# A change to a kernel

A Trainium2 kernel in Tile. Each change is traced through the code before it is run; then its result is given, and at the end why.

## The inputs

From the reference program:

~~~python
D_MODEL = 1024
BATCH = 1
SEQ = 1024
DEPTH = 1
DEC_BATCH = 1
DEC_SEQ = 256
PAST_LEN = 128
N_MIXERS = 2
CONV_WIDTH = 3
MLSTM_HEADS = 8
QK_DIM = D_MODEL // (2 * MLSTM_HEADS)
V_DIM = D_MODEL // MLSTM_HEADS
QK_W = MLSTM_HEADS * QK_DIM
MLSTM_PROJ = 2 * QK_W + 2 * D_MODEL + 4 * MLSTM_HEADS
CHUNK = 128
D_FF = -(-8 * D_MODEL // (3 * 256)) * 256
EPS = 1e-6
kernel_name = "hybrid_conv_mlstm_bidir_encoder"
_drawn_inputs = setup_inputs
def setup_inputs(seed: int = 0) -> dict:
    key = jax.random.key(seed)
    ks = jax.random.split(key, 16)
    n_conv = (DEPTH + N_MIXERS - 1) // N_MIXERS
    n_ml = DEPTH // N_MIXERS
    H = MLSTM_HEADS
    nrm = lambda k, s, scale: jax.random.normal(k, s, jnp.float32) * scale
    gb = jax.random.normal(ks[7], (n_ml, 4 * H), jnp.float32)
    gate_offset = jnp.concatenate([jnp.zeros((H,)), 3.0 * jnp.ones((H,)),
                                   jnp.zeros((H,)), 3.0 * jnp.ones((H,))]).astype(jnp.float32)
    return {
        "x_prompt": nrm(ks[0], (BATCH, SEQ, D_MODEL), 1.0),
        "x_sample": nrm(ks[1], (DEC_BATCH, DEC_SEQ, D_MODEL), 1.0),
        "norms": 1.0 + nrm(ks[2], (DEPTH, 4, D_MODEL), 0.05),
        "conv_w_in": nrm(ks[3], (n_conv, D_MODEL, 3 * D_MODEL), D_MODEL ** -0.5),
        "conv_w": nrm(ks[4], (n_conv, CONV_WIDTH, D_MODEL), CONV_WIDTH ** -0.5),
        "conv_w_out": nrm(ks[5], (n_conv, D_MODEL, D_MODEL), D_MODEL ** -0.5),
        "mlstm_w_in": nrm(ks[6], (n_ml, D_MODEL, MLSTM_PROJ), D_MODEL ** -0.5),
        "mlstm_b_gate": gate_offset + 0.3 * gb,
        "mlstm_norm": 1.0 + nrm(ks[8], (n_ml, D_MODEL), 0.05),
        "mlstm_w_out": nrm(ks[9], (n_ml, D_MODEL, D_MODEL), D_MODEL ** -0.5),
        "ffn_w_in": nrm(ks[10], (DEPTH, D_MODEL, 2 * D_FF), D_MODEL ** -0.5),
        "ffn_w_out": nrm(ks[11], (DEPTH, D_FF, D_MODEL), D_FF ** -0.5),
    }
def setup_inputs(seed=0):
    import zlib
    import numpy as np
    out = dict(_drawn_inputs(seed))
    spreads = {}
    factors = {}
    for name, (base, spread) in spreads.items():
        noise = np.random.default_rng([zlib.crc32(name.encode()), seed]).standard_normal(out[name].shape)
        drawn = base * np.exp(spread * noise) if base else spread * noise
        out[name] = __import__('jax').numpy.asarray(drawn.astype(out[name].dtype))
    for name, factor in factors.items():
        out[name] = (out[name] * factor).astype(out[name].dtype)
    return out
~~~

## The kernel

This version passes the check below.

~~~python
from contextlib import ExitStack
import concourse.bass as bass
import concourse.tile as tile
from concourse import mybir
from concourse._compat import with_exitstack
from concourse.masks import make_identity
F32 = mybir.dt.float32
F32R = mybir.dt.float32r
AF = mybir.ActivationFunctionType
ALU = mybir.AluOpType
P = 128
D = 1024
KD = D // P
H = D // 2
SEQ_P, SEQ_S = 1024, 256
T = SEQ_P + SEQ_S
NT = T // P
F = 2816
KF = F // P
EPS = 1e-6
CH = [(0, 512), (512, 512), (1024, 256)]
GROUPS = [[2 * j, 2 * j + 1] for j in range(9)] + [[18, 19, 20, 21]]
@with_exitstack
def encoder_kernel(ctx: ExitStack, tc: tile.TileContext, xT, x, g0T, gB, cwT, w1, w2, w3, w4, out_p, out_s):
    nc = tc.nc
    PS = bass.MemoryType.PSUM
    const = ctx.enter_context(tc.tile_pool(name="const", bufs=1))
    tmp = ctx.enter_context(tc.tile_pool(name="tmp", bufs=3))
    raws = ctx.enter_context(tc.tile_pool(name="raws", bufs=2))
    ring = ctx.enter_context(tc.tile_pool(name="ring", bufs=3))
    big = ctx.enter_context(tc.tile_pool(name="big", bufs=1))
    ps = ctx.enter_context(tc.tile_pool(name="ps", bufs=8, space=PS))
    dram = ctx.enter_context(tc.tile_pool(name="dram", bufs=1, space=bass.MemoryType.DRAM))
    g0 = const.tile([P, KD], F32, tag="g0", name="g0")
    nc.scalar.dma_start(g0, g0T)
    cw = const.tile([P, 3, KD], F32, tag="cw", name="cw")
    nc.scalar.dma_start(cw, cwT)
    ident = const.tile([P, P], F32, tag="ident", name="ident")
    make_identity(nc, ident)
    nhalf = const.tile([P, 4], F32, tag="nhalf", name="nhalf")
    nc.vector.memset(nhalf, -0.5)
    x1d = dram.tile([NT, P, D], F32, tag="x1d", name="x1d")
    def f32(ap):
        return ap.bitcast(F32)
    def split(hi, lo, src):
        nc.scalar.activation(hi, src, AF.Copy)
        nc.vector.tensor_tensor(out=lo, in0=src, in1=f32(hi), op=ALU.subtract)
    def new_ps(name):
        return ps.tile([P, 512], F32, tag="mm", name=name)
    order = []
    for d in range(KD):
        order += [("w1", s * KD + d) for s in (1, 2, 0)]
    order += [("w2", k) for k in range(KD)]
    for f in range(KF):
        order += [("w3", f), ("w3", KF + f)]
        for grp in GROUPS:
            if f == min(grp[-1] + 1, KF - 1):
                order += [("w4", k) for k in grp]
    pos = {key: i for i, key in enumerate(order)}
    srcs = {"w1": w1, "w2": w2, "w3": w3, "w4": w4}
    raw_tiles, w_tiles, home = {}, {}, {}
    state = {"raw": 0, "split": 0}
    def load_raw(i, pieces=1):
        kind, a = order[i]
        r = raws.tile([P, D], F32, tag="raw", name=f"raw{i}")
        raw_tiles[i] = r
        n = D // pieces
        for p in range(pieces):
            nc.sync.dma_start(r[:, p * n : (p + 1) * n], srcs[kind][a][:, p * n : (p + 1) * n])
            yield
    def ensure(i, pieces=1):
        i = min(i, len(order) - 1)
        while state["raw"] <= min(i + 1, len(order) - 1):
            for _ in load_raw(state["raw"]):
                pass
            state["raw"] += 1
        while state["split"] <= i:
            s = state["split"]
            if order[s] in home:
                hi, lo = home[order[s]](s)
            else:
                hi = ring.tile([P, D], F32R, tag="wh", name=f"wh{s}")
                lo = ring.tile([P, D], F32R, tag="wl", name=f"wl{s}")
            r = raw_tiles.pop(s)
            n = D // pieces
            for p in range(pieces):
                sl = slice(p * n, (p + 1) * n)
                split(hi[:, sl], lo[:, sl], r[:, sl])
            w_tiles[s] = (hi, lo)
            state["split"] += 1
    def mm_feat(outs, wt, xs):
        hi, lo = wt
        for k in range(KD):
            sl = slice(k * P, (k + 1) * P)
            for j, (w, part) in enumerate(((hi, 0), (hi, 1), (lo, 0))):
                for o, c, n in outs:
                    nc.tensor.matmul(
                        o[:, :n], w[:, sl], xs(c, k, part),
                        start=k == 0 and j == 0, stop=k == KD - 1 and j == 2,
                    )
    def mm_tok(outs, xs, wts):
        for k, (hi, lo) in enumerate(wts):
            for j, (part, w) in enumerate(((0, hi), (0, lo), (1, hi))):
                for h, o in enumerate(outs):
                    nc.tensor.matmul(
                        o, xs(k, part), w[:, h * H : (h + 1) * H],
                        start=k == 0 and j == 0, stop=k == len(wts) - 1 and j == 2,
                    )
    def rstd(dst, sums, n):
        nc.vector.tensor_scalar(out=dst, in0=sums, scalar1=1.0 / D, scalar2=EPS, op0=ALU.mult, op1=ALU.add)
        nc.gpsimd.tensor_tensor(out=dst, in0=dst, in1=nhalf[:, :n], op=ALU.pow)
    def small(n, name):
        return tmp.tile([P, 4], F32, tag="small", name=name, bufs=8)[:, :n]
    def bigtile(c, part, dt, name):
        return big.tile([P, KD, CH[c][1]], dt, tag=f"b{part}{c}", name=name)
    z = {}
    with tc.tile_pool(name="ph1", bufs=1) as ph:
        ones = ph.tile([P, P], F32, tag="ones", name="ones")
        nc.vector.memset(ones, 1.0)
        UW = T + 4
        u = ph.tile([P, UW], F32, tag="u", name="u")
        for col in (0, SEQ_P + 1, SEQ_P + 2, UW - 1):
            nc.vector.memset(u[:, col : col + 1], 0.0)
        r1 = ph.tile([P, T], F32, tag="r1", name="r1")
        r2 = ph.tile([P, T], F32, tag="r2", name="r2")
        def u_off(t):
            return 1 + t if t < SEQ_P else 3 + t
        xts, h1 = [], []
        def load_x(c, k0, k1):
            t0, n = CH[c]
            if k0 == 0:
                xts.append(bigtile(c, "h", F32, f"xt{c}"))
            nc.sync.dma_start(xts[c][:, k0:k1], xT[k0:k1, :, t0 : t0 + n].rearrange("k p t -> p k t"))
        first = load_raw(0, 2)
        next(first)
        load_x(0, 0, 1)
        load_x(0, 1, 2)
        next(first, None)
        load_x(0, 2, 4)
        load_x(0, 4, 6)
        load_x(0, 6, 8)
        next(first, None)
        state["raw"] = 1
        def split_x(c):
            n = CH[c][1]
            hh = ph.tile([P, KD, n], F32R, tag=f"hh{c}", name=f"hh{c}")
            hl = ph.tile([P, KD, n], F32R, tag=f"hl{c}", name=f"hl{c}")
            h1.append((hh, hl))
            for k in range(KD):
                s = g0[:, k : k + 1]
                nc.scalar.activation(hh[:, k], xts[c][:, k], AF.Copy, scale=s)
                nc.vector.scalar_tensor_tensor(
                    out=hl[:, k], in0=xts[c][:, k], scalar=s, in1=f32(hh[:, k]),
                    op0=ALU.mult, op1=ALU.subtract,
                )
        sums = {}
        def sumsq_x(c):
            n = CH[c][1]
            sq = bigtile(c, "l", F32, f"sq{c}")
            sums[c] = sq[:, 0]
            for k in range(KD):
                nc.scalar.activation(sq[:, k], xts[c][:, k], AF.Square)
                if k:
                    nc.vector.tensor_tensor(out=sq[:, 0], in0=sq[:, 0], in1=sq[:, k], op=ALU.add)
        dgs = {}
        def stats_a(c):
            q = CH[c][1] // P
            st = new_ps(f"st{c}")
            for i in range(q):
                nc.tensor.matmul(
                    st[:, i : i + 1], sums[c][:, i * P : (i + 1) * P], ones[:, 0:1], start=True, stop=True
                )
            r = small(q, f"rx{c}")
            rstd(r, st[:, :q], q)
            dg = tmp.tile([P, 512], F32, tag="tb", name=f"dg{c}")
            for i in range(q):
                nc.vector.tensor_scalar(
                    out=dg[:, i * P : (i + 1) * P], in0=ident, scalar1=r[:, i : i + 1], scalar2=None,
                    op0=ALU.mult,
                )
            dgs[c] = dg
        def stats_b(c):
            t0, n = CH[c]
            bc = new_ps(f"bc{c}")
            nc.tensor.matmul(bc[:, :n], ones, dgs[c][:, :n], start=True, stop=True)
            a = r1[:, t0 : t0 + n]
            nc.scalar.activation(a, bc[:, :n], AF.Copy)
            nc.scalar.activation(r2[:, t0 : t0 + n], bc[:, :n], AF.Square)
        hx = lambda c, k, part: h1[c][part][:, k, :]
        pt, tb, cs = {}, {}, {}
        def mm1(d, s, chunks):
            outs = []
            for c in chunks:
                pt[s, c] = new_ps(f"p{s}{d}_{c}")
                outs.append((pt[s, c], c, CH[c][1]))
            mm_feat(outs, w_tiles[pos["w1", s * KD + d]], hx)
        def evac_c(d, c):
            t0, n = CH[c]
            cs[c] = tmp.tile([P, 512], F32, tag="ta", name=f"cs{d}_{c}")
            nc.vector.tensor_tensor(
                out=cs[c][:, :n], in0=pt[1, c][:, :n], in1=r2[:, t0 : t0 + n], op=ALU.mult
            )
        def evac_v(d, c):
            t0, n = CH[c]
            uo = u_off(t0)
            nc.vector.tensor_tensor(
                out=u[:, uo : uo + n], in0=cs[c][:, :n], in1=pt[2, c][:, :n], op=ALU.mult
            )
        def conv(d, c):
            t0, n = CH[c]
            uo = u_off(t0) - 1
            tb[c] = tmp.tile([P, 512], F32, tag="tb", name=f"tb{d}_{c}")
            t = tb[c][:, :n]
            nc.scalar.activation(t, u[:, uo : uo + n], AF.Copy, scale=cw[:, 0, d : d + 1])
            for j in (1, 2):
                nc.vector.scalar_tensor_tensor(
                    out=t, in0=u[:, uo + j : uo + j + n], scalar=cw[:, j, d : d + 1], in1=t,
                    op0=ALU.mult, op1=ALU.add,
                )
            nc.vector.tensor_tensor(out=t, in0=t, in1=r1[:, t0 : t0 + n], op=ALU.mult)
        def evac_b(d, c):
            n = CH[c][1]
            if c not in z:
                z[c] = tuple(bigtile(c, part, F32R, f"z{part}{c}") for part in "hl")
            zt = tmp.tile([P, 512], F32, tag="ta", name=f"zt{d}_{c}")
            nc.vector.tensor_tensor(out=zt[:, :n], in0=tb[c][:, :n], in1=pt[0, c][:, :n], op=ALU.mult)
            split(z[c][0][:, d], z[c][1][:, d], zt[:, :n])
        ensure(0, 2)
        split_x(0)
        ensure(1)
        load_x(1, 0, 4)
        load_x(1, 4, 8)
        mm1(0, 1, [0])
        sumsq_x(0)
        ensure(2)
        mm1(0, 2, [0])
        load_x(2, 0, 8)
        split_x(1)
        stats_a(0)
        mm1(0, 0, [0])
        stats_b(0)
        sumsq_x(1)
        evac_c(0, 0)
        evac_v(0, 0)
        mm1(0, 1, [1])
        split_x(2)
        stats_a(1)
        mm1(0, 2, [1])
        stats_b(1)
        sumsq_x(2)
        evac_c(0, 1)
        evac_v(0, 1)
        mm1(0, 0, [1])
        stats_a(2)
        mm1(0, 1, [2])
        stats_b(2)
        ensure(3)
        evac_c(0, 2)
        mm1(0, 2, [2])
        evac_v(0, 2)
        mm1(0, 0, [2])
        ensure(4)
        for c in range(3):
            conv(0, c)
            evac_b(0, c)
        for d in range(1, KD):
            for s in (1, 2, 0):
                ensure(pos["w1", s * KD + d] + 2)
                mm1(d, s, range(3))
                for c in range(3):
                    {1: evac_c, 2: evac_v, 0: evac_b}[s](d, c)
                if s == 2:
                    for c in range(3):
                        conv(d, c)
    h2 = {}
    with tc.tile_pool(name="ph2", bufs=1) as ph:
        for k in range(3, KD):
            home["w2", k] = lambda s: (
                ph.tile([P, D], F32R, tag=f"w2h{s}", name=f"w2h{s}"),
                ph.tile([P, D], F32R, tag=f"w2l{s}", name=f"w2l{s}"),
            )
        gb = []
        for i in (0, 1):
            gb.append(ph.tile([P, D], F32, tag=f"gb{i}", name=f"gb{i}"))
            nc.sync.dma_start(gb[i], gB[i].partition_broadcast(P))
        hts = {}
        def sumsq(parts, name):
            acc = small(2, name)
            for h, src in enumerate(parts):
                junk = tmp.tile([P, 512], F32, tag="ta", name=f"j_{name}_{h}")
                nc.scalar.activation(junk, src, AF.Square, accum_out=acc[:, h : h + 1])
            tot = small(1, name + "t")
            nc.vector.tensor_tensor(out=tot, in0=acc[:, 0:1], in1=acc[:, 1:2], op=ALU.add)
            rstd(tot, tot, 1)
            return tot
        def halves(ap):
            return [ap[:, :H], ap[:, H:]]
        def transposes(i):
            c = min(i // 4, 2)
            if c not in h2:
                h2[c] = tuple(bigtile(c, part, F32R, f"h2{part}{c}") for part in "hl")
            t0 = i * P - CH[c][0]
            for q in range(2):
                o = new_ps(f"tr{i}_{q}")
                for k in range(4):
                    nc.tensor.transpose(
                        o[:, k * P : (k + 1) * P], hts[i][:, (4 * q + k) * P : (4 * q + k + 1) * P], ident
                    )
                ov = o.rearrange("p (k t) -> p k t", k=4)
                split(
                    h2[c][0][:, 4 * q : 4 * q + 4, t0 : t0 + P],
                    h2[c][1][:, 4 * q : 4 * q + 4, t0 : t0 + P],
                    ov,
                )
        w2t = []
        for i in range(NT):
            c = min(i // 4, 2)
            t0 = i * P - CH[c][0]
            if i == 0:
                ensure(pos["w2", KD - 1])
                w2t = [w_tiles[pos["w2", k]] for k in range(KD)]
            xt = ph.tile([P, D], F32, tag="xt", name=f"x{i}", bufs=2)
            nc.sync.dma_start(xt, x[i])
            o = [new_ps(f"mx{i}_{h}") for h in range(2)]
            mm_tok(o, lambda k, part: z[c][part][:, k, t0 : t0 + P], w2t)
            r = sumsq(o, f"n1_{i}")
            x1 = ph.tile([P, D], F32, tag="x1", name=f"x1_{i}", bufs=2)
            for h in range(2):
                sl = slice(h * H, (h + 1) * H)
                nc.vector.scalar_tensor_tensor(
                    out=x1[:, sl], in0=o[h], scalar=r, in1=gb[0][:, sl], op0=ALU.mult, op1=ALU.mult
                )
            nc.vector.tensor_tensor(out=x1, in0=x1, in1=xt, op=ALU.add)
            nc.sync.dma_start(x1d[i], x1)
            r = sumsq(halves(x1), f"n2_{i}")
            hts[i] = ph.tile([P, D], F32, tag="ht", name=f"ht{i}", bufs=2)
            nc.vector.scalar_tensor_tensor(
                out=hts[i], in0=x1, scalar=r, in1=gb[1], op0=ALU.mult, op1=ALU.mult
            )
            if i:
                transposes(i - 1)
            if i == NT - 1:
                ensure(pos["w3", KF] + 1)
        xs2 = lambda c, k, part: h2[c][part][:, k, :]
        ig, iu = pos["w3", 0], pos["w3", KF]
        outs0 = {(s, c): new_ps(f"f0{s}_{c}") for s in (0, 1) for c in (0, 1)}
        mm_feat([(outs0[0, c], c, 512) for c in (0, 1)], w_tiles[ig], xs2)
        transposes(NT - 1)
        mm_feat([(outs0[1, c], c, 512) for c in (0, 1)], w_tiles[iu], xs2)
        for s in (0, 1):
            outs0[s, 2] = new_ps(f"f0{s}_2")
            mm_feat([(outs0[s, 2], 2, 256)], w_tiles[(ig, iu)[s]], xs2)
    with tc.tile_pool(name="ph3", bufs=1) as ph:
        yacc = [ph.tile([P, D], F32, tag=f"y{i}", name=f"y{i}") for i in range(NT)]
        acts = {}
        for k in range(KF - 2):
            home["w4", k] = lambda s: (
                ph.tile([P, D], F32R, tag="w4h", name=f"w4h{s}", bufs=2),
                ph.tile([P, D], F32R, tag="w4l", name=f"w4l{s}", bufs=2),
            )
        def act_evac(f, outs):
            ah = ph.tile([P, T], F32R, tag="ah", name=f"ah{f}", bufs=4)
            al = ph.tile([P, T], F32R, tag="al", name=f"al{f}", bufs=4)
            acts[f] = (ah, al)
            for c, (t0, n) in enumerate(CH):
                sl = tmp.tile([P, 512], F32, tag="ta", name=f"sl{f}_{c}")
                nc.scalar.activation(sl[:, :n], outs[0, c][:, :n], AF.Silu)
                a = tmp.tile([P, 512], F32, tag="tb", name=f"a{f}_{c}")
                nc.vector.tensor_tensor(out=a[:, :n], in0=sl[:, :n], in1=outs[1, c][:, :n], op=ALU.mult)
                split(ah[:, t0 : t0 + n], al[:, t0 : t0 + n], a[:, :n])
        def ffn_in(f):
            outs = {}
            for s in (0, 1):
                i = pos["w3", s * KF + f]
                ensure(i + 2)
                for c in range(3):
                    outs[s, c] = new_ps(f"f{f}{s}_{c}")
                mm_feat([(outs[s, c], c, CH[c][1]) for c in range(3)], w_tiles[i], xs2)
            act_evac(f, outs)
        def ffn_out(grp):
            last = grp[-1] == KF - 1
            ensure(pos["w4", grp[-1]] + 2)
            wts = [w_tiles[pos["w4", k]] for k in grp]
            if last:
                g3 = raws.tile([P, D], F32, tag="raw", name="g3")
                nc.sync.dma_start(g3, gB[2].partition_broadcast(P))
            for i in range(NT):
                o = [new_ps(f"o{grp[0]}_{i}_{h}") for h in range(2)]
                mm_tok(o, lambda k, part: acts[grp[k]][part][:, i * P : (i + 1) * P], wts)
                y = yacc[i]
                for h in range(2):
                    sl = slice(h * H, (h + 1) * H)
                    if grp[0] == 0:
                        nc.scalar.activation(y[:, sl], o[h], AF.Copy)
                    else:
                        nc.vector.tensor_tensor(out=y[:, sl], in0=y[:, sl], in1=o[h], op=ALU.add)
                if last:
                    r = sumsq(halves(y), f"n3_{i}")
                    xr = raws.tile([P, D], F32, tag="raw", name=f"xr{i}")
                    nc.sync.dma_start(xr, x1d[i])
                    dst = out_p[i] if i < SEQ_P // P else out_s[i - SEQ_P // P]
                    for h in range(2):
                        sl = slice(h * H, (h + 1) * H)
                        nc.vector.scalar_tensor_tensor(
                            out=y[:, sl], in0=y[:, sl], scalar=r, in1=g3[:, sl], op0=ALU.mult, op1=ALU.mult
                        )
                        nc.vector.tensor_tensor(out=y[:, sl], in0=y[:, sl], in1=xr[:, sl], op=ALU.add)
                        nc.sync.dma_start(dst[:, sl], y[:, sl])
        act_evac(0, outs0)
        for f in range(1, KF):
            ffn_in(f)
            for grp in GROUPS:
                if f == min(grp[-1] + 1, KF - 1):
                    ffn_out(grp)
def kernel(
    x_prompt, x_sample, norms, conv_w_in, conv_w, conv_w_out,
    mlstm_w_in, mlstm_b_gate, mlstm_norm, mlstm_w_out, ffn_w_in, ffn_w_out,
):
    import numpy as np
    import concourse.bacc as bacc
    from concourse.bass_utils import run_bass_kernel_spmd
    a = np.ascontiguousarray
    def tiled(w, nm):
        return a(np.asarray(w).reshape(KD, P, nm, P).transpose(2, 1, 0, 3).reshape(nm, P, D))
    x = np.concatenate([np.asarray(x_prompt)[0], np.asarray(x_sample)[0]], axis=0)
    nr = np.asarray(norms)[0]
    ins = {
        "xT": a(x.T.reshape(KD, P, T)),
        "x": a(x.reshape(NT, P, D)),
        "g0T": a(nr[0].reshape(KD, P).T),
        "gB": a(nr[1:4]),
        "cwT": a(np.asarray(conv_w)[0].reshape(3, KD, P).transpose(2, 0, 1)),
        "w1": tiled(conv_w_in[0], 3 * KD),
        "w2": a(np.asarray(conv_w_out)[0].reshape(KD, P, D)),
        "w3": tiled(ffn_w_in[0], 2 * KF),
        "w4": a(np.asarray(ffn_w_out)[0].reshape(KF, P, D)),
    }
    outs = {"out_p": (SEQ_P // P, P, D), "out_s": (SEQ_S // P, P, D)}
    nc = bacc.Bacc("TRN2", target_bir_lowering=False, num_devices=1, dynamic_dma_scratch_size=1024)
    args = [nc.dram_tensor(k, v.shape, F32, kind="ExternalInput").ap() for k, v in ins.items()]
    args += [nc.dram_tensor(k, s, F32, kind="ExternalOutput").ap() for k, s in outs.items()]
    with tile.TileContext(nc) as tc:
        encoder_kernel(tc, *args)
    r = run_bass_kernel_spmd(nc, [ins], core_ids=[0])
    got = r.results[0]
    return (
        got["out_p"].reshape(1, SEQ_P, D),
        got["out_s"].reshape(1, SEQ_S, D),
    )
~~~

## The check

Each version is built for the chip and then run in the instruction-level simulator with its race detector on. The run must end, and the outputs must be finite and agree with the reference within bounds. A version can fail by a data race, a semaphore race, a deadlock, NaN or inf, wrong values, a read of memory that it has not written, or a refusal by the build. The simulator fills memory that was never written with NaN and refuses most reads of bytes that still belong to an earlier tile. Tile gives a tile its slot at its first write; tiles of one tag take their slots in the order in which the code first writes them, while other ready work may be reordered; a deadlock over slots is found when the kernel is built. The race detector takes semaphore waits and drains, with what follows from them, as order. Queue order serves between TensorE's matmuls and transposes, except in the row-tile case below; on another engine it does not order a compute instruction's write after an earlier compute instruction's read, whatever the distance. It also counts as data races, when nothing orders them, two engines on one PSUM bank and 32-partition quadrant, reads included; two matmuls from different row tiles of one tiling mode into one bank and quadrant; and two Pool instructions in which different Q7 cores both read or both write the same 16 partitions, the cores being counted from each operand's start partition. A wait on an engine's compute instruction covers its earlier compute instructions. Most reads of SBUF or PSUM bytes last written under another tensor's name are refused, padding included.

## Change 1, to the kernel above

~~~diff
--- before.py
+++ after.py
@@ -31,14 +31,15 @@
     big = ctx.enter_context(tc.tile_pool(name="big", bufs=1))
     ps = ctx.enter_context(tc.tile_pool(name="ps", bufs=8, space=PS))
     dram = ctx.enter_context(tc.tile_pool(name="dram", bufs=1, space=bass.MemoryType.DRAM))
+    nhalf = const.tile([P, 4], F32, tag="nhalf", name="nhalf")
+    nc.vector.memset(nhalf, -0.5)
     g0 = const.tile([P, KD], F32, tag="g0", name="g0")
     nc.scalar.dma_start(g0, g0T)
+    warm = const.tile([P, 4], F32, tag="warm", name="warm")
+    nc.scalar.activation(warm, nhalf, AF.Copy)
     cw = const.tile([P, 3, KD], F32, tag="cw", name="cw")
-    nc.scalar.dma_start(cw, cwT)
     ident = const.tile([P, P], F32, tag="ident", name="ident")
     make_identity(nc, ident)
-    nhalf = const.tile([P, 4], F32, tag="nhalf", name="nhalf")
-    nc.vector.memset(nhalf, -0.5)
     x1d = dram.tile([NT, P, D], F32, tag="x1d", name="x1d")
     def f32(ap):
         return ap.bitcast(F32)
@@ -60,19 +61,14 @@
     srcs = {"w1": w1, "w2": w2, "w3": w3, "w4": w4}
     raw_tiles, w_tiles, home = {}, {}, {}
     state = {"raw": 0, "split": 0}
-    def load_raw(i, pieces=1):
+    def load_raw(i):
         kind, a = order[i]
-        r = raws.tile([P, D], F32, tag="raw", name=f"raw{i}")
-        raw_tiles[i] = r
-        n = D // pieces
-        for p in range(pieces):
-            nc.sync.dma_start(r[:, p * n : (p + 1) * n], srcs[kind][a][:, p * n : (p + 1) * n])
-            yield
-    def ensure(i, pieces=1):
+        raw_tiles[i] = raws.tile([P, D], F32, tag="raw", name=f"raw{i}")
+        nc.sync.dma_start(raw_tiles[i], srcs[kind][a])
+    def ensure(i):
         i = min(i, len(order) - 1)
         while state["raw"] <= min(i + 1, len(order) - 1):
-            for _ in load_raw(state["raw"]):
-                pass
+            load_raw(state["raw"])
             state["raw"] += 1
         while state["split"] <= i:
             s = state["split"]
@@ -81,11 +77,7 @@
             else:
                 hi = ring.tile([P, D], F32R, tag="wh", name=f"wh{s}")
                 lo = ring.tile([P, D], F32R, tag="wl", name=f"wl{s}")
-            r = raw_tiles.pop(s)
-            n = D // pieces
-            for p in range(pieces):
-                sl = slice(p * n, (p + 1) * n)
-                split(hi[:, sl], lo[:, sl], r[:, sl])
+            split(hi, lo, raw_tiles.pop(s))
             w_tiles[s] = (hi, lo)
             state["split"] += 1
     def mm_feat(outs, wt, xs):
@@ -106,6 +98,7 @@
                         o, xs(k, part), w[:, h * H : (h + 1) * H],
                         start=k == 0 and j == 0, stop=k == len(wts) - 1 and j == 2,
                     )
+            yield k
     def rstd(dst, sums, n):
         nc.vector.tensor_scalar(out=dst, in0=sums, scalar1=1.0 / D, scalar2=EPS, op0=ALU.mult, op1=ALU.add)
         nc.gpsimd.tensor_tensor(out=dst, in0=dst, in1=nhalf[:, :n], op=ALU.pow)
@@ -131,22 +124,25 @@
             if k0 == 0:
                 xts.append(bigtile(c, "h", F32, f"xt{c}"))
             nc.sync.dma_start(xts[c][:, k0:k1], xT[k0:k1, :, t0 : t0 + n].rearrange("k p t -> p k t"))
-        first = load_raw(0, 2)
-        next(first)
-        load_x(0, 0, 1)
-        load_x(0, 1, 2)
-        next(first, None)
-        load_x(0, 2, 4)
-        load_x(0, 4, 6)
-        load_x(0, 6, 8)
-        next(first, None)
-        state["raw"] = 1
-        def split_x(c):
+        stage = bigtile(1, "l", F32, "stage")
+        wd = w1.rearrange("(s d) p (k c) -> d k p s c", s=3, k=KD)
+        for k in range(KD):
+            load_x(0, k, k + 1)
+            nc.sync.dma_start(stage[:, k, : 3 * P].rearrange("p (s c) -> p s c", s=3), wd[0, k])
+        nc.sync.dma_start(cw, cwT)
+        for i in range(3):
+            w_tiles[i] = tuple(
+                ring.tile([P, D], F32R, tag=f"w{part}", name=f"w{part}{i}") for part in "hl"
+            )
+        state["raw"] = state["split"] = 3
+        def split_x(c, ks=range(KD)):
             n = CH[c][1]
-            hh = ph.tile([P, KD, n], F32R, tag=f"hh{c}", name=f"hh{c}")
-            hl = ph.tile([P, KD, n], F32R, tag=f"hl{c}", name=f"hl{c}")
-            h1.append((hh, hl))
-            for k in range(KD):
+            if ks[0] == 0:
+                h1.append(
+                    tuple(ph.tile([P, KD, n], F32R, tag=f"h{part}{c}", name=f"h{part}{c}") for part in "hl")
+                )
+            hh, hl = h1[c]
+            for k in ks:
                 s = g0[:, k : k + 1]
                 nc.scalar.activation(hh[:, k], xts[c][:, k], AF.Copy, scale=s)
                 nc.vector.scalar_tensor_tensor(
@@ -225,42 +221,54 @@
             zt = tmp.tile([P, 512], F32, tag="ta", name=f"zt{d}_{c}")
             nc.vector.tensor_tensor(out=zt[:, :n], in0=tb[c][:, :n], in1=pt[0, c][:, :n], op=ALU.mult)
             split(z[c][0][:, d], z[c][1][:, d], zt[:, :n])
-        ensure(0, 2)
-        split_x(0)
-        ensure(1)
+        for s in (1, 2, 0):
+            pt[s, 0] = new_ps(f"p{s}0_0")
+        for k in range(KD):
+            split_x(0, [k])
+            for i in range(3):
+                hi, lo = w_tiles[i]
+                sl = slice(k * P, (k + 1) * P)
+                src = (1, 2, 0)[i] * P
+                split(hi[:, sl], lo[:, sl], stage[:, k, src : src + P])
+            for i, s in enumerate((1, 2, 0)):
+                hi, lo = w_tiles[i]
+                sl = slice(k * P, (k + 1) * P)
+                for j, (w, part) in enumerate(((hi, 0), (hi, 1), (lo, 0))):
+                    nc.tensor.matmul(
+                        pt[s, 0], w[:, sl], hx(0, k, part),
+                        start=k == 0 and j == 0, stop=k == KD - 1 and j == 2,
+                    )
         load_x(1, 0, 4)
         load_x(1, 4, 8)
-        mm1(0, 1, [0])
-        sumsq_x(0)
-        ensure(2)
-        mm1(0, 2, [0])
         load_x(2, 0, 8)
         split_x(1)
+        sumsq_x(0)
+        mm1(0, 1, [1])
         stats_a(0)
-        mm1(0, 0, [0])
+        split_x(2)
+        mm1(0, 2, [1])
         stats_b(0)
-        sumsq_x(1)
         evac_c(0, 0)
         evac_v(0, 0)
-        mm1(0, 1, [1])
-        split_x(2)
+        sumsq_x(1)
+        mm1(0, 0, [1])
+        conv(0, 0)
+        evac_b(0, 0)
         stats_a(1)
-        mm1(0, 2, [1])
+        mm1(0, 1, [2])
         stats_b(1)
-        sumsq_x(2)
         evac_c(0, 1)
         evac_v(0, 1)
-        mm1(0, 0, [1])
+        sumsq_x(2)
+        mm1(0, 2, [2])
+        ensure(3)
         stats_a(2)
-        mm1(0, 1, [2])
+        mm1(0, 0, [2])
         stats_b(2)
-        ensure(3)
         evac_c(0, 2)
-        mm1(0, 2, [2])
         evac_v(0, 2)
-        mm1(0, 0, [2])
         ensure(4)
-        for c in range(3):
+        for c in (1, 2):
             conv(0, c)
             evac_b(0, c)
         for d in range(1, KD):
@@ -312,17 +320,27 @@
                     h2[c][1][:, 4 * q : 4 * q + 4, t0 : t0 + P],
                     ov,
                 )
-        w2t = []
+        ensure(pos["w2", KD - 1])
+        w2t = [w_tiles[pos["w2", k]] for k in range(KD)]
+        mx = {}
+        def mm2(*tiles):
+            runs = []
+            for i in tiles:
+                mx[i] = [new_ps(f"mx{i}_{h}") for h in range(2)]
+                c = min(i // 4, 2)
+                t0 = i * P - CH[c][0]
+                xs = lambda k, part, c=c, t0=t0: z[c][part][:, k, t0 : t0 + P]
+                runs.append(mm_tok(mx[i], xs, w2t))
+            for _ in zip(*runs):
+                pass
         for i in range(NT):
-            c = min(i // 4, 2)
-            t0 = i * P - CH[c][0]
-            if i == 0:
-                ensure(pos["w2", KD - 1])
-                w2t = [w_tiles[pos["w2", k]] for k in range(KD)]
             xt = ph.tile([P, D], F32, tag="xt", name=f"x{i}", bufs=2)
             nc.sync.dma_start(xt, x[i])
-            o = [new_ps(f"mx{i}_{h}") for h in range(2)]
-            mm_tok(o, lambda k, part: z[c][part][:, k, t0 : t0 + P], w2t)
+            if i == 0:
+                mm2(0, 1)
+            elif i > 1:
+                mm2(i)
+            o = mx.pop(i)
             r = sumsq(o, f"n1_{i}")
             x1 = ph.tile([P, D], F32, tag="x1", name=f"x1_{i}", bufs=2)
             for h in range(2):
@@ -333,18 +351,19 @@
             nc.vector.tensor_tensor(out=x1, in0=x1, in1=xt, op=ALU.add)
             nc.sync.dma_start(x1d[i], x1)
             r = sumsq(halves(x1), f"n2_{i}")
-            hts[i] = ph.tile([P, D], F32, tag="ht", name=f"ht{i}", bufs=2)
+            hts[i] = ph.tile([P, D], F32, tag="ht", name=f"ht{i}", bufs=3)
             nc.vector.scalar_tensor_tensor(
                 out=hts[i], in0=x1, scalar=r, in1=gb[1], op0=ALU.mult, op1=ALU.mult
             )
-            if i:
-                transposes(i - 1)
+            if i > 1:
+                transposes(i - 2)
             if i == NT - 1:
                 ensure(pos["w3", KF] + 1)
         xs2 = lambda c, k, part: h2[c][part][:, k, :]
         ig, iu = pos["w3", 0], pos["w3", KF]
         outs0 = {(s, c): new_ps(f"f0{s}_{c}") for s in (0, 1) for c in (0, 1)}
         mm_feat([(outs0[0, c], c, 512) for c in (0, 1)], w_tiles[ig], xs2)
+        transposes(NT - 2)
         transposes(NT - 1)
         mm_feat([(outs0[1, c], c, 512) for c in (0, 1)], w_tiles[iu], xs2)
         for s in (0, 1):
@@ -385,9 +404,17 @@
                 g3 = raws.tile([P, D], F32, tag="raw", name="g3")
                 nc.sync.dma_start(g3, gB[2].partition_broadcast(P))
             for i in range(NT):
+                y = yacc[i]
+                end = last and i == NT - 1
+                xs = lambda k, part: acts[grp[k]][part][:, i * P : (i + 1) * P]
                 o = [new_ps(f"o{grp[0]}_{i}_{h}") for h in range(2)]
-                mm_tok(o, lambda k, part: acts[grp[k]][part][:, i * P : (i + 1) * P], wts)
-                y = yacc[i]
+                if end:
+                    for h in range(2):
+                        for _ in mm_tok([o[h]], xs, [[w[:, h * H : (h + 1) * H] for w in hl] for hl in wts]):
+                            pass
+                else:
+                    for _ in mm_tok(o, xs, wts):
+                        pass
                 for h in range(2):
                     sl = slice(h * H, (h + 1) * H)
                     if grp[0] == 0:
@@ -395,17 +422,23 @@
                     else:
                         nc.vector.tensor_tensor(out=y[:, sl], in0=y[:, sl], in1=o[h], op=ALU.add)
                 if last:
-                    r = sumsq(halves(y), f"n3_{i}")
-                    xr = raws.tile([P, D], F32, tag="raw", name=f"xr{i}")
-                    nc.sync.dma_start(xr, x1d[i])
-                    dst = out_p[i] if i < SEQ_P // P else out_s[i - SEQ_P // P]
-                    for h in range(2):
-                        sl = slice(h * H, (h + 1) * H)
-                        nc.vector.scalar_tensor_tensor(
-                            out=y[:, sl], in0=y[:, sl], scalar=r, in1=g3[:, sl], op0=ALU.mult, op1=ALU.mult
-                        )
-                        nc.vector.tensor_tensor(out=y[:, sl], in0=y[:, sl], in1=xr[:, sl], op=ALU.add)
-                        nc.sync.dma_start(dst[:, sl], y[:, sl])
+                    if i:
+                        finish(i - 1, g3)
+                    if end:
+                        finish(i, g3)
+        def finish(i, g3):
+            y = yacc[i]
+            r = sumsq(halves(y), f"n3_{i}")
+            xr = raws.tile([P, D], F32, tag="raw", name=f"xr{i}")
+            nc.sync.dma_start(xr, x1d[i])
+            dst = out_p[i] if i < SEQ_P // P else out_s[i - SEQ_P // P]
+            for h in range(2):
+                sl = slice(h * H, (h + 1) * H)
+                nc.vector.scalar_tensor_tensor(
+                    out=y[:, sl], in0=y[:, sl], scalar=r, in1=g3[:, sl], op0=ALU.mult, op1=ALU.mult
+                )
+                nc.vector.tensor_tensor(out=y[:, sl], in0=y[:, sl], in1=xr[:, sl], op=ALU.add)
+                nc.sync.dma_start(dst[:, sl], y[:, sl])
         act_evac(0, outs0)
         for f in range(1, KF):
             ffn_in(f)
~~~

### Trace

1. Hunks in order.
- Constants: `nhalf` moves up; new `warm` [P,4] written by ScalarE from `nhalf`; the `cw` load leaves this place.
- `load_raw`/`ensure` lose `pieces`; tags raw, wh, wl are unchanged.
- `mm_tok` becomes a generator through `yield k`.
- Start-up: new `stage` [P,8,512] on tag `bl1`, view `wd`, `cw` loaded on sync, `w_tiles[0..2]` on wh/wl, `state` set to 3; `split_x` takes `ks`.
- The d=0 schedule is rewritten; `conv(0, 0)` and `evac_b(0, 0)` move earlier. This touches `u`, mm, ta, tb, `bh*`, `bl*`.
- Phase 2: `mm2`, ht `bufs=3` (4 KiB more), transposes lag by two, `transposes(NT - 2)` added.
- Phase 3: last tile done per half; `finish` delayed by one tile.

2. Constants. `warm` reads `nhalf` after `nc.vector.memset(nhalf, -0.5)`; it is an fp32 SBUF to SBUF copy, and `const` grows by one small tile. The neighbouring ScalarE entries are the `g0` DMA before it and the first `hh` activation after it, which share no bytes with `warm`. `nc.sync.dma_start(cw, cwT)` is traced before any `conv`, so `cw` has its writer.

3. `stage` indexing. `w1` is [24, 128, 1024]; `(s d)` with s=3 gives d=8, matching `s * KD + d`. `wd[0, k]` is [p, s, c] = [128, 3, 128], and the destination `stage[:, k, :384]` viewed as [128, 3, 128] agrees, partition dimension first. `order[0..2]` is s = 1, 2, 0, and `src = (1, 2, 0)[i] * P` gives 128, 256, 0. Reads end at column 384, inside what was written; columns 384..511 are never read. `w_tiles[i]` is filled slice by slice for k=0..7, each slice before its matmuls, and is whole before `mm1(0, 1, [1])`. `pos["w1", 8]` = 0 holds s=1, as needed.

4. The three accumulation groups `pt[1,0]`, `pt[2,0]`, `pt[0,0]` interleave, each in its own [P,512] tile. The Trainium skill, page "PSUM — Partial Sum Buffer", states that a first matmul clears written-bits only in the bank holding its output, so the three starts at k=0, j=0 do not disturb each other. `split_x(0, [k])` allocates at `ks[0] == 0` only, and `range(KD)[0]` is 0 for chunks 1 and 2, so `h1` is appended in order 0, 1, 2.

5. Slots in `big` and the ring. Tag `bl1` holds `stage`, then `sq1`, then `zl1`; `stage` is last read by the k=7 splits, traced before `sumsq_x(1)`. Tag `bh0`: `xt0` is last read in `sumsq_x(0)`, before `evac_b(0, 0)` writes `zh0`. Tag `bl0`: `sq0` is last read in `stats_a(0)`, before `zl0`. `ensure(3)` writes `wh3` into the slot of tile 0, last read by `mm1(0, 1, [2])`, traced earlier. `ensure(4)` needs tile 1, last read by `mm1(0, 2, [2])`. The raw tag starts at `raw3`, `raw4`, two slots.

6. PSUM slots, eight of tag mm. Live after each stage:
- p10, p20, p00 (3); p11 (4); st0 comes and goes; p21 (5); bc0 comes and goes.
- `evac_c(0, 0)` and `evac_v(0, 0)` free p10 and p20 (3); p01 (4); `evac_b(0, 0)` frees p00.
- st1, p12, bc1 raise the count to at most 6; `evac_c(0, 1)` and `evac_v(0, 1)` free two.
The count stays under 8. For tb (3 slots): dg0, tb0_0, dg1, dg2, tb0_1, tb0_2, each with its predecessor three back already read. No cycle over slots appears here.

7. Does the early `conv(0, 0)` read only written bytes of `u`? `UW` = 1284. The memsets cover columns 0, 1025, 1026 and 1283 only. `evac_v(0, 0)` has `uo = u_off(0)` = 1 and n = 512, so `out=u[:, uo : uo + n]` writes columns 1..512. In `conv(0, 0)`, `uo = u_off(t0) - 1` = 0:
- the activation reads columns 0..511, all written;
- j=1 reads 1..512, all written;
- j=2, `in0=u[:, uo + j : uo + j + n]`, reads 2..513.
Column 513 is token 512, the first token of chunk 1, since chunks 0 and 1 are one sequence. Its first writer is `evac_v(0, 1)`, with `u_off(512)` = 513, writing 513..1024.

8. Order of the two. The new list reads `conv(0, 0)`, `evac_b(0, 0)`, `stats_a(1)`, `mm1(0, 1, [2])`, `stats_b(1)`, `evac_c(0, 1)`, `evac_v(0, 1)`. The read of column 513 is traced before its first write. Dependencies follow the trace, so `evac_v(0, 1)` is a write after that read and is held behind it; no schedule brings it forward. The old code ran all three `conv` calls after every `evac_v`, and that ordering went with the removed block. `u` lives in `ph1`, the first pool in that space, so no earlier tile owned the bytes. The j=2 VectorE instruction therefore reads column 513 on all 128 partitions while it has never been written.

9. Consequence if the read yields the NaN fill. `tb0_0[:, 511]` becomes NaN, then `zt`, then `z[0][*][:, 0, 511]`. The w2 matmul for tile 3 contracts over that k=0 slice, so token 511 is NaN in all features, through `x1` and on to `out_p[3]`. The unwritten read comes first in that chain. Trips d=1..7 are unaffected: `evac_v` runs for all three chunks before `conv(d, c)`.

10. `mm2(0, 1)` with `zip`. On the ninth round the first generator is exhausted and `zip` stops; the second has yielded k=7 after emitting its matmuls, including `stop`, so nothing is lost. The lambda binds `c` and `t0` by default arguments. At i=1 no `mm2` runs and `mx.pop(1)` finds the pair. Every `mm_tok` call in phase 3 is now iterated.

11. Transposes. i=2..9 give `transposes(0..7)`, then 8 and 9 follow. ht has 3 slots: `ht3` needs the slot of `ht0`, read by `transposes(0)` at i=2. `transposes(0)` writes `h2[0]` on `bh0`/`bl0`, whose `z[0]` is still read by `mm2(3)`, traced later at i=3. In the old code `transposes(0)` came at i=1, earlier still, so the lag only shortens this wait. The PSUM slots held meanwhile are tr0 (2) plus mx3 (2), which fit. The first `mm_feat` on chunks 0 and 1 needs tiles 0..7, all transposed before it. `ph2` grows to about 76 KiB against about 95 KiB for `ph1`.

12. Phase 3 end. With a single output, h=0 in `mm_tok`, and `w[:, 0:H]` of the pre-sliced half is the whole half. `finish` runs for 0..8 at i=1..9 and for 9 at `end`. On the raw tag `g3` keeps one slot and `xr{i}` passes through the other, each released by its own adds. `finish` is defined before `ffn_out` is called.

13. Weighing. Steps 2-6 and 10-12 close, and no build refusal or slot cycle shows in the printed lines. The fault in steps 7-8 is certain on every schedule and lies in phase 1. The run is expected to fail at the j=2 read of `u[:, 513]` in `conv(0, 0)`, a read of memory never written. NaN at token 511 is the second-ranked form, should the read itself be let through.

Verdict before the run: it reads memory that it has not written, or goes out of bounds (chance of passing: 2 in 100).

### Result

The version read memory that it had not written, or went out of bounds.

~~~text
RuntimeError: Attempt to read data for sbuf tensor u_93 (id: 12) accessed memory that's partially uninitialized
~~~

## Trying a fix

Steps 7 and 8 found it: `u_93` is `u`, and the "partially uninitialized" read fits the j=2 slice 2..513 in `conv(0, 0)`, whose column 513 awaits `evac_v(0, 1)`. The repair must trace that writer first, so the early convolution moves directly behind it.

~~~diff
--- before.py
+++ after.py
@@ -253,6 +253,4 @@
         sumsq_x(1)
         mm1(0, 0, [1])
-        conv(0, 0)
-        evac_b(0, 0)
         stats_a(1)
         mm1(0, 1, [2])
@@ -260,4 +258,6 @@
         evac_c(0, 1)
         evac_v(0, 1)
+        conv(0, 0)
+        evac_b(0, 0)
         sumsq_x(2)
         mm1(0, 2, [2])
~~~

With columns 1..1024 of `u` written before `conv(0, 0)`, its three reads are covered; chunks 1 and 2 end on the zeroed columns 1025 and 1283. The new risk is `p00` held longer: with p11, p21, p01, p12 and bc1 the live PSUM count is six of eight. For tb, dg0, dg1 and tb0_0 fill three slots, and dg0 is already read. Space is unchanged. A fault later in the run could still have been hidden, mainly in the phase 2 reordering. Chance of passing: 90 in 100.

The patched version passed the check.

The run confirms that `conv(0, 0)` and `evac_b(0, 0)` work behind `evac_v(0, 1)`, and that phases 2 and 3 run through; the patched version was not run on a chip. The patch cures the fault: column 513 gets its value before the read. It gives up only the early place of chunk 0's convolution, ahead of `mm1(0, 1, [2])`, and still keeps it ahead of chunks 1 and 2. No hunk was tested alone.

## Why change 1 failed

The rule that decides the case comes from the check and the code: every column that a windowed read takes needs a write traced before it. For chunk 0 the last tap reaches one column into chunk 1, and no memset covers that column.

Before the change the same `conv` lines were protected by the loop `for c in range(3)`, placed after all three `evac_v` calls.

A chip would be harmed too (not run): the code shows stale bytes replacing token 512's term in the convolution of token 511, which then reaches `out_p[3]`.

The trace in hindsight. Steps 7 and 8 decided it, and the run with the two calls moved bears them out.

Step 8 is false in "the first pool in that space": `const`, `tmp`, `raws`, `ring` and `big` are opened in SBUF earlier; `ph1` is the first phase pool, so no released phase pool preceded `u`. Step 11's "about 76 KiB" holds: per partition w2 40, gb 8, xt 8, x1 8 and ht 12 give 76.

The result settles step 13's doubt: the read itself is refused, before any NaN reaches an output. The patched version keeps the lines of steps 2-5 and 10-12. Step 6's peak of six PSUM slots also holds with `evac_b(0, 0)` moved down, since p00, p11, p21, p01, p12 and bc1 are then live. The trace named no second fault, and the run showed none.

To carry over. When a windowed read such as a 3-tap convolution is moved earlier in a chunked schedule, compute the first and last column each tap reads and check that the neighbouring chunk's writer is traced before it.
